# A change to a kernel

A Trainium2 kernel in Tile. Each change is traced through the code before it is run; then its result is given, and at the end why.

## The inputs

From the reference program:

~~~python
D_MODEL = 1024
BATCH = 1
SEQ = 512
DEPTH = 2
GRID_W = 64
CTX_LEN = 256
N_MIXERS = 3
EPS = 1e-6
N_HEADS = 16
N_KV_HEADS = 4
HEAD_DIM = D_MODEL // N_HEADS
Q_PER_KV = N_HEADS // N_KV_HEADS
QKV_DIM = (N_HEADS + 2 * N_KV_HEADS) * HEAD_DIM
ROPE_THETA = 10000.0
Q_BLOCK = 128
POOL_WINDOWS = (2, 4, 8, 16)
POOL_GROUP = D_MODEL // len(POOL_WINDOWS)
SSM_D_INNER = 2 * D_MODEL
SSM_HEAD_DIM = 64
SSM_HEADS = SSM_D_INNER // SSM_HEAD_DIM
SSM_GROUPS = 4
SSM_HPG = SSM_HEADS // SSM_GROUPS
SSM_STATE = 128
SSM_CONV = 4
SSM_CHUNK = 128
SSM_GN = SSM_GROUPS * SSM_STATE
SSM_CONV_DIM = SSM_D_INNER + 2 * SSM_GN
SSM_IN_DIM = SSM_D_INNER + SSM_CONV_DIM + 2 * SSM_HEADS
DT_MIN = 0.001
DT_MAX = 0.1
MOE_GROUPS = 4
MOE_EXPERTS_PER_GROUP = 8
MOE_EXPERTS = MOE_GROUPS * MOE_EXPERTS_PER_GROUP
MOE_TOPK = 2
MOE_HIDDEN = 512
MOE_BLOCK = 256
N_ATTN_LAYERS = (DEPTH + 2) // N_MIXERS
N_POOL_LAYERS = (DEPTH + 1) // N_MIXERS
N_SSM_LAYERS = DEPTH // N_MIXERS
~~~

The reference program's inputs, by name, type and shape:

~~~text
x: float32 [1, 512, 1024]
c: float32 [1, 1024]
ctx: float32 [1, 256, 1024]
c_ctx: float32 [1024]
w_ada: float32 [2, 1024, 6144]
b_ada: float32 [2, 6144]
norm_mix_g: float32 [2, 1024]
norm_ffn_g: float32 [2, 1024]
final_norm_g: float32 [1024]
attn_w_qkv: float32 [1, 1024, 1536]
attn_w_o: float32 [1, 1024, 1024]
attn_q_norm_g: float32 [1, 64]
attn_k_norm_g: float32 [1, 64]
pool_w: float32 [1, 4, 256, 256]
pool_scale: float32 [1, 1024]
ssm_w_in: float32 [0, 1024, 5184]
ssm_conv_w: float32 [0, 4, 3072]
ssm_conv_b: float32 [0, 3072]
ssm_dt_bias: float32 [0, 2, 32]
ssm_a_log: float32 [0, 2, 32]
ssm_d: float32 [0, 2, 32]
ssm_norm_g: float32 [0, 2048]
ssm_w_out: float32 [0, 2048, 1024]
moe_w_router_group: float32 [2, 1024, 4]
moe_w_router_expert: float32 [2, 1024, 32]
moe_w_gate_up: float32 [2, 32, 1024, 1024]
moe_w_down: float32 [2, 32, 512, 1024]
~~~

## The kernel

This version passes the check below. Parts that the changes do not touch are left out, as marked.

~~~python
from collections import deque
from contextlib import ExitStack, nullcontext
import numpy as np
import concourse.bass as bass
import concourse.tile as tile
from concourse import bacc, mybir
from concourse.bass import ds
from concourse.bass_utils import run_bass_kernel_spmd
F32 = mybir.dt.float32
F32R = mybir.dt.float32r
BF16 = mybir.dt.bfloat16
I32 = mybir.dt.int32
AF = mybir.ActivationFunctionType
ALU = mybir.AluOpType
AX = mybir.AxisListType.X
PSUM = bass.MemoryType.PSUM
D = 1024
KD = D // 128
SEQ = 512
NT = SEQ // 128
CTX = 256
NC_ = CTX // 128
NKEY = SEQ + CTX
# ... lines 24 to 28 left out
NE = 32
NG = 4
EPG = NE // NG
NPAIR = NE // 2
CAP = 64
GRID_W = 64
WINDOWS = (2, 4, 8, 16)
# ... lines 36 to 42 stand in the diff
               ("thr", 8), ("edge", 4 * 16), ("cos", NT * HD), ("sin", NT * HD)):
    _C[_n] = (_off, _off + _w)
    _off += _w
NCONST = _off
def make_consts():
# ... lines 48 to 54 left out
    put("iota", np.arange(SEQ)[None] + 1)
# ... lines 56 to 61 left out
    edge = [np.float32(w) / (np.minimum(t + w // 2, SEQ) - np.maximum(t - w // 2, 0)).astype(np.float32) for w in WINDOWS]
    put("edge", np.concatenate(edge)[None])
    nf = HD // 4
    inv = (np.float32(10000.0) ** (-np.arange(nf, dtype=np.float32) / np.float32(nf))).astype(np.float32)
# ... lines 66 to 74 left out
class Stream:
# ... lines 76 to 80 left out
    def add(self, src, shape):
        self.todo.append((src, shape))
    def fill(self, limit=None):
        if limit is not None:
            self.limit = limit
        while self.todo and self.out < self.limit:
            src, shape = self.todo.popleft()
# ... lines 88 to 101 left out
    def __init__(self, pool, bufs, names=None):
        self.pool, self.bufs, self.names = pool, bufs, names or {}
    def tile(self, shape, dt, tag=None, name=None, bufs=None):
        tag = self.names.get(tag, tag)
        return self.pool.tile(shape, dt, tag=tag, name=name, bufs=self.bufs[tag])
class Fixed:
    def __init__(self, banks):
        self.tiles = {t: [banks.tile([128, 512], F32, tag=t, name="f" + t) for _ in range(n)] for t, n in banks.bufs.items()}
        self.n = dict.fromkeys(self.tiles, 0)
    def tile(self, shape, dt, tag=None, name=None, bufs=None):
        self.n[tag] += 1
        return self.tiles[tag][self.n[tag] % len(self.tiles[tag])]
class Kernel:
    def __init__(self, tc, a, out, stop=None):
        self.tc, self.nc, self.a, self.out, self.stop = tc, tc.nc, a, out, stop
    def build(self):
        tc, nc, a = self.tc, self.nc, self.a
        with ExitStack() as es:
            self.es = es
            pool = lambda s, name, bufs=1, **k: s.enter_context(tc.tile_pool(name=name, bufs=bufs, **k))
            self.pool = pool
            self.cp = pool(es, "const")
            self.sm = pool(es, "small", 2)
# ... lines 125 to 129 left out
                self.attention_layer(sa)
            if self.stop == "attn":
                return self.dump_x()
# ... lines 133 to 141 stand in the diff
                        unit()
                    return self.dump_x()
                self.pool_layer(comb)
                if self.stop == "pool":
                    return self.dump_x()
                self.route()
# ... lines 148 to 151 left out
    def load_x(self):
        self.xt = [self.big([128, 2, D], F32, "x") for _ in range(2)]
        for j in range(NT):
            self.nc.sync.dma_start(self.x(j), self.a["x"][j * 128:(j + 1) * 128])
    def x(self, j):
        return self.xt[j // 2][:, j % 2]
    def load_consts(self):
# ... lines 159 to 165 left out
        self.xc = self.big([128, NC_, D], F32, "xc")
# ... lines 167 to 171 left out
        self.tcol, self.w32, self.w4, self.thr, self.edge = g("tcol"), g("w32"), g("w4"), g("thr"), g("edge")
        self.tri_b = cp.tile([128, 128], BF16, name="tri_b")
        self.ones_b = cp.tile([128, 128], BF16, name="ones_b")
        nc.vector.memset(self.ones_b, 1.0)
        self.cols = cp.tile([128, 48], F32, name="cols")
        self.AB = {}
        self.biases = [cp.tile([128, 512], F32, name=f"bias{i}") for i in range(2)]
        for t in self.biases:
            nc.gpsimd.memset(t, 0.0)
        self.gates = [cp.tile([128, 512], F32, name=f"gates{i}") for i in range(2)]
    def load_late_consts(self):
        n = self.cst.shape[1]
        self.nc.sync.dma_start(self.cst[:, 128:], self.a["consts"][:, 128:n])
    def plan_stream(self):
        a = self.a
        st = self.st = Stream(self.nc, self.s8)
        def ada(i, b, ks=range(KD)):
            for k in ks:
                st.add(a["w_ada"][i][k * 128:(k + 1) * 128, b * 2048:(b + 1) * 2048], [128, 2048])
        def cols(w, n):
            for h in range(2):
                st.add(w[h * 512:(h + 1) * 512, n * 512:(n + 1) * 512].rearrange("(k p) n -> p k n", p=128), [128, 4, 512])
        ada(0, 0)
        cols(a["attn_w_qkv"], 2)
        cols(a["attn_w_qkv"], 0)
# ... lines 197 to 207 stand in the diff
                    st.add(a["moe_w_gate_up"][i, e, q * 256:(q + 1) * 256].rearrange("(k p) n -> p k n", p=128), [128, 2, D])
        def down(i, p):
            for q in range(2):
# ... lines 211 to 221 stand in the diff
        p = ps.tile([128, 512], F32, tag="tr", name="pc")
        nc.tensor.transpose(p[:, :48], self.rowsA, self.ident[:48, :48])
        nc.vector.tensor_copy(self.cols, p[:, :48])
        self.cond = self.cp.tile([128, KD, 32], F32, name="cond")
# ... lines 226 to 235 stand in the diff
        for c in range(2 if i == b == 0 else 1):
            nc.sync.dma_start(self.ada_b.rearrange("(j c) n -> j c n", c=32)[:, c], bias)
    def ada_part(self):
        nc = self.nc
        k, j = divmod(self.ada_k, 4)
        if j == 0:
            self.ada_w = self.st.get()
        nc.tensor.matmul(self.ada_ps[32 * j:32 * j + 32], self.cond[:, k], self.ada_w[:, j * 512:(j + 1) * 512],
                         start=(k == 0), stop=(k == KD - 1), tile_position=(0, 32 * j))
        if j == 3:
            self.st.done()
        self.ada_k += 1
        if self.ada_k == 4 * KD:
            self.ada_rows = self.sm.tile([128, 512], F32, name="ada_rows", bufs=1)
            nc.vector.tensor_add(self.ada_rows, self.ada_ps, self.ada_b)
    def ada_some(self, n, to_end=False):
        for _ in range(n):
            i, b, k = next(self.ada, (0, 0, None))
            if k is None:
                return
            if k == 0:
                self.ada_begin(self.ps, i, b)
            if k < 4 * KD:
                self.ada_part()
            if k == 4 * KD - 1 and not to_end:
                return
            if k == 4 * KD:
                self.ada_end(self.ps3)
    def ada_end(self, ps, tag="tr"):
        nc = self.nc
        i, b = self.ada_ib
        rows = self.ada_rows
        if b:
            q = slice(64 * (b - 1), 64 * b)
            nc.vector.tensor_copy(self.gates[i][q], rows[q])
        p = ps.tile([128, 512], F32, tag=tag, name="pa")
        pv = p.rearrange("p (n j c) -> p n j c", n=4, c=32)
        for n in range(4):
            nc.tensor.transpose(p[:, n * 128:(n + 1) * 128], rows[:, n * 128:(n + 1) * 128], self.ident)
        gains = {1: self.cols[:, 16 + 8 * i:24 + 8 * i], 4: self.cols[:, 32 + 8 * i:40 + 8 * i]}
        tv = lambda z: z.rearrange("p (j n) -> p n j", j=2)
        for m in (2 * b, 2 * b + 1):
            if m in (2, 5):
                continue
            for cond in range(2 if (i == 0 and m < 2) else 1):
                t = self.cp.tile([128, KD], F32, name=f"mod{i}{m}{cond}")
                j0 = 2 * (m % 2)
                src = pv[:, :, j0:j0 + 2, cond]
                if m in gains:
                    nc.vector.scalar_tensor_tensor(tv(t), src, 1.0, tv(gains[m]), op0=ALU.add, op1=ALU.mult)
                else:
                    nc.vector.tensor_copy(tv(t), src)
                self.AB[i, m, cond] = t
    def row_bcast(self, bank, i, m, g):
        nc = self.nc
        for h in range(2):
            j = (0 if m == 2 else 2) + h
            p = bank("tr")
            nc.tensor.matmul(p, self.ident[:, 32 * j:32 * j + 1].to_broadcast([128, 128]), self.gates[i], start=True, stop=True)
            nc.vector.tensor_copy(g[:, h * 512:(h + 1) * 512], p)
    def rstd_of(self, ss, n, d, name, fill=None):
        nc, sm = self.nc, self.sm
        v = sm.tile([128, n], F32, name=name + "v")
        nc.vector.tensor_scalar(v, ss, 1.0 / d, EPS, op0=ALU.mult, op1=ALU.add)
        r = sm.tile([128, n], F32, name=name + "r")
        nc.scalar.activation(r, v, AF.Sqrt)
        if fill:
            fill()
        nc.vector.reciprocal(r, r)
        t = sm.tile([128, n], F32, name=name + "t")
        nc.vector.tensor_mul(t, r, r)
        nc.vector.tensor_mul(t, t, v)
        nc.vector.tensor_scalar(t, t, -0.5, 1.5, op0=ALU.mult, op1=ALU.add)
        nc.vector.tensor_mul(r, r, t)
        return r
    def sumsq(self, xs, outs):
        nc = self.nc
        ss = self.sm.tile([128, len(xs)], F32, name="ss")
        for j, x in enumerate(xs):
            junk = outs[j]
# ... lines 316 to 320 left out
    def big(self, shape, dt, name):
        return self.s8.tile(shape, dt, tag="s8", name=name)
    def split(self, w, hi, lo, eng=None):
        self.nc.scalar.activation(hi, w, AF.Copy)
        (eng or self.nc.vector).tensor_tensor(lo, w, hi.bitcast(F32), op=ALU.subtract)
# ... lines 326 to 345 left out
    def attention_layer(self, sa):
# ... lines 347 to 351 left out
        self.ps = Banks(pool(sa, "psA", 1, space=PSUM), {"o": 1, "ada": 1}, {"lg": "ada"})
        with ExitStack() as s1:
            self.ps3 = Banks(pool(s1, "psP", 1, space=PSUM), {"mm": 3, "tr": 3})
            self.project(s1)
        self.ps3 = Banks(pool(sa, "psS", 1, space=PSUM), {"S": 2, "PT": 2}, {"tr": "PT"})
        self.pp = pool(sa, "P", 2)
        self.attend()
    def project(self, s1):
        nc, a, st, pool, sm, ps, ps3 = self.nc, self.a, self.st, self.pool, self.sm, self.ps, self.ps3
        ap = self.ap
# ... lines 362 to 368 stand in the diff
        st.fill(KD + 2)
        st.limit = 3
        nc.sync.dma_start(rope.rearrange("p a t d -> p (a t d)"), a["consts"][:, _C["cos"][0]:_C["sin"][1]])
# ... lines 372 to 375 left out
        xn = [self.big([128, 2, D], F32, "xn") for _ in range(3)]
        xnj = lambda j: xn[j // 2][:, j % 2]
        def square(js, n, eng, ss):
            x, o = self.xc[:, js[n] - NT] if js[n] >= NT else self.x(js[n]), xnj(js[n])
            if eng is nc.scalar:
                nc.scalar.activation(o, x, AF.Square, accum_out=ss[:, n:n + 1])
# ... lines 382 to 390 left out
        ss = sm.tile([128, 2], F32, name="ss2")
# ... lines 392 to 400 left out
                p = ps3.tile([128, 512], F32, tag="tr", name="ph")
# ... lines 402 to 408 left out
        def h_make(cond, k):
            tg = f"q{k % 3 + 1}"
            h32 = tp.tile([128, 512], F32, tag=tg, bufs=2, name="h32")
            if cond == 0:
# ... lines 413 to 415 left out
                hi, lo = (hT[z, k // 4][:, k % 4] for z in range(2))
            else:
                hi, lo = (hT[z, 2][:, k:k + 2].rearrange("p k t -> p (k t)") for z in range(2))
# ... lines 419 to 426 left out
        for _ in range(4 * KD):
            self.ada_part()
        js = range(NT)
        ss = sm.tile([128, NT], F32, name="ss4")
        square(js, 0, nc.scalar, ss)
        self.ada_end(ps3)
        for part in range(2):
# ... lines 434 to 441 left out
        for _ in range(4):
# ... lines 443 to 445 left out
        for j, eng in enumerate((nc.scalar, nc.gpsimd, nc.vector, nc.gpsimd)):
# ... lines 447 to 457 left out
        def turned(ch, j, p, meanwhile):
            nh, tab = (8, tabs["q"]) if ch < 2 else (NKV, tabs["k"])
            w = nh * HD
            sq = tp.tile([128, 512], F32, tag="q2", name="sq", bufs=2)
# ... lines 462 to 466 left out
            ss = sm.tile([128, nh], F32, name=f"ssh{nh}")
# ... lines 468 to 497 left out
                pt = self.ps3.tile([128, 512], F32, tag="tr", name="pqt")
# ... lines 499 to 555 left out
        self.last = lambda: place(*hl)
        self.ada_some(16)
    def attend(self):
        nc, st, sm, ps, ps3 = self.nc, self.st, self.sm, self.ps, self.ps3
# ... lines 560 to 590 left out
        def values(n, cs):
            kp, qt, gp, _ = steps[n]
# ... lines 593 to 611 left out
        for n in range(N + 3):
            if n < N:
                if n % (N // 2) == 0:
                    for part in range(2):
                        self.ohl[n // (N // 2), part] = self.big([128, 4, SEQ], F32R, "ohl")
                scores(n)
            if 0 < n <= N:
                d = [turn(n - 1, c2) for c2 in range(2)]
                nc.scalar.activation(*d[0], AF.Copy)
            if n < N:
# ... lines 622 to 628 stand in the diff
                d = turn(n - 1, 2)
                (nc.vector.tensor_copy if n % 2 else nc.scalar.copy)(*d)
            if n == 4:
                self.last()
            if n == N - 4:
                self.ada_some(999, True)
# ... lines 635 to 658 left out
        fw = self.fw = self.big([128, 2, D], F32, "fw")
        last = None
        for j in range(NT):
            p = self.out_product(j, w2)
            if j == 0:
                self.row_bcast(self.bank, 0, 5, fw[:, 0])
            if last:
                last()
            self.out_add(1, j, p)
            y, yT = (self.pp.tile([128, D], F32, tag="P", name="y") for _ in range(2))
            nc.scalar.activation(yT[:, 512:], self.x(j)[:, 512:], AF.Square, accum_out=self.ssh[1][:, j:j + 1])
            ss = sm.tile([128, 1], F32, name="ss1")
            nc.vector.tensor_add(ss, self.ssh[0][:, j:j + 1], self.ssh[1][:, j:j + 1])
# ... lines 672 to 678 stand in the diff
        return (self.ps if tag == "lg" else self.ps3).tile([128, 512], F32, tag=tag, name="pb")
    def prepare_out(self):
        self.gw = self.big([128, 2, D], F32, "gw")
        self.row_bcast(self.bank, 0, 2, self.gw[:, 0])
        self.nc.sync.dma_start(self.gw[:, 1], self.a["w_router"][0].rearrange("p k n -> p (k n)"))
    def prepare_route(self):
        self.router(0, self.gw[:, 1])
# ... lines 686 to 695 left out
    def router(self, i, dst):
        nc = self.nc
        w = dst.rearrange("p (k n) -> p k n", n=128)
        A, B = self.AB[i, 4, 0], self.AB[i, 3, 0]
        p = self.bank("tr")
        for k in range(KD):
            nc.tensor.matmul(p[:, :128], B[:, k:k + 1].to_broadcast([128, 128]), w[:, k], start=(k == 0), stop=(k == KD - 1))
        self.bw = self.sm.tile([128, NG + NE], F32, name="bw", bufs=1)
        nc.vector.tensor_copy(self.bw, p[:, :NG + NE])
        nc.vector.tensor_tensor(w, w, A[:, :, None].to_broadcast([128, KD, 128]), op=ALU.mult)
        self.wr = w
    def norm_begin(self):
        self.parts = [[self.big([128, 2, D], F32R, "xnp") for _ in range(2)] for _ in range(2)]
        self.L = self.sm.tile([128, NT, NG + NE], F32, name="L", bufs=1)
        self.lg = self.bank("lg")
    def split_norm(self, j, y, eng):
# ... lines 712 to 734 stand in the diff
        L = self.L
        G = L[:, :, 0:NG]
# ... lines 737 to 744 stand in the diff
        og = t([NT, NG], "og")
        first(og, G, m4, self.w4, NG)
        v.tensor_scalar(og, og, -1.0, BIG, op0=ALU.add, op1=ALU.mult)
        le = t([NT, NE], "le")
        for j in range(NT):
            v.tensor_tensor(le[:, j].rearrange("p (g e) -> p g e", g=NG), L[:, j, NG:].rearrange("p (g e) -> p g e", g=NG),
                            b(og[:, j], EPG), op=ALU.add)
        oh, top = [], []
        for c in range(2):
            top.append(t([NT], f"v{c}"))
            v.tensor_reduce(top[c], le, axis=AX, op=ALU.max)
            oh.append(t([NT, NE], f"oh{c}"))
# ... lines 757 to 770 stand in the diff
        thr = t([8], "thr")
        nr = t([1], "nr")
        v.tensor_scalar(thr, self.thr, cnt, None, op0=ALU.is_lt)
        v.tensor_reduce(nr, thr, axis=AX, op=ALU.add)
        self.rounds = t([1], "rounds", I32)
        v.tensor_copy(self.rounds, nr)
        rk = self.rk = t([NT, NE], "rk")
        v.scalar_tensor_tensor(rk.rearrange("p a b -> p (a b)"), pr[:, :NT * NE], 1.0, M.rearrange("p a b -> p (a b)"),
                               op0=ALU.add, op1=ALU.mult)
        self.oh, self.top, self.m4, self.pr, self.M = oh, top, m4, pr, M
    def shares(self):
        nc, mp, v = self.nc, self.mp, self.nc.vector
        t = lambda shape, name, dt=F32: mp.tile([128] + shape, dt, name="r_" + name)
        G, top = self.L[:, :, 0:NG], self.top
        pg = t([NT, NG], "pg")
        v.tensor_tensor(pg, G, self.m4[:, :, None].to_broadcast([128, NT, NG]), op=ALU.subtract)
        nc.scalar.activation(pg, pg, AF.Exp)
        gate = t([NT], "gate")
        v.tensor_reduce(gate, pg, axis=AX, op=ALU.add)
# ... lines 790 to 795 left out
        v.tensor_scalar(den, e2, 1.0, None, op0=ALU.add)
# ... lines 797 to 801 left out
        v.tensor_tensor(whl[:, 1], w, whl[:, 0].bitcast(F32), op=ALU.subtract)
        return whl
    def slots(self):
        nc, mp, pm, v = self.nc, self.mp, self.pm, self.nc.vector
# ... lines 806 to 812 stand in the diff
            rc = t([NT], f"rc{c}")
            v.tensor_reduce(rc, tmp, axis=AX, op=ALU.add)
# ... lines 815 to 821 stand in the diff
                nc.tensor.matmul(pw[:, :3 * NE], ro[:, c, j], rhs[:, c, j].rearrange("p a b -> p (a b)"), start=(n == 0), stop=(n == 7))
                n += 1
        sl = t([3, NE], "sl")
        v.tensor_copy(sl.rearrange("p a b -> p (a b)"), pw[:, :3 * NE])
        self.sinv, self.sw = t([NPAIR], "sinv"), t([NPAIR], "sw")
        for e in range(2):
            q = slice(64 * e, 64 * e + 64)
            v.tensor_copy(self.sinv[q], sl[q, 0, e::2])
            v.tensor_tensor(self.sw[q], sl[q, 1, e::2], sl[q, 2, e::2], op=ALU.add)
    def gather(self, i, k, OH, n, xe):
        nc, pm = self.nc, self.pm
# ... lines 833 to 840 stand in the diff
        if k % 2:
            nc.vector.tensor_scalar(xe, p[:, :n], A[:, k:k + 1], B[:, k:k + 1], op0=ALU.mult, op1=ALU.add)
        else:
            nc.scalar.activation(xe, p[:, :n], AF.Identity, bias=B[:, k:k + 1], scale=A[:, k:k + 1])
    def up(self, xe, off, weights, before=lambda k: None, after=lambda k: None):
        nc, mp, pm = self.nc, self.mp, self.pm
        pg = pm.tile([128, 512], F32, tag="g", name="pgate")
        pu = pm.tile([128, 512], F32, tag="u", name="pup")
        for k in range(KD):
            before(k)
            w = weights(k)
            for h, p in enumerate((pg, pu)):
                for e in range(2):
                    nc.tensor.matmul(p[64 * e:64 * e + 64], xe(k)[:, off + 64 * e:off + 64 * e + 64],
                                     w[e][:, h * 512:(h + 1) * 512], start=(k == 0), stop=(k == KD - 1), tile_position=(0, 64 * e))
            after(k)
        s = mp.tile([128, 512], F32, name="silu")
        nc.scalar.activation(s, pg, AF.Silu)
        act = mp.tile([128, 512], F32, name="act")
        nc.vector.tensor_mul(act, s, pu)
        return act
    def turn_act(self, act):
        nc, mp, pm = self.nc, self.mp, self.pm
        pt = pm.tile([128, 512], F32, tag="t", name="paT")
        for j in range(4):
            nc.tensor.transpose(pt[:, j * 128:(j + 1) * 128], act[:, j * 128:(j + 1) * 128], self.ident)
        aT = mp.tile([128, 4, 128], F32, name="aT")
        nc.scalar.activation(aT.rearrange("p a b -> p (a b)"), pt, AF.Copy)
        return aT
    def down(self, aT, weights, w, gf, after=lambda k: None):
        nc, mp, pm = self.nc, self.mp, self.pm
        py = [pm.tile([128, 512], F32, tag="y", name="py") for _ in range(2)]
        for j in range(4):
            wd = weights(j)
            for h in range(2):
                for e in range(2):
                    nc.tensor.matmul(py[h][64 * e:64 * e + 64], aT[:, j, 64 * e:64 * e + 64], wd[e][:, h * 512:(h + 1) * 512],
# ... lines 878 to 896 stand in the diff
            xs = self.x(j)[:, h * 512:(h + 1) * 512]
            nc.vector.tensor_add(xs, xs, p)
        return [lambda j=j, h=h: unit(j, h) for h in range(2) for j in range(NT)]
    def overflow(self, i, gf):
        nc, tc, mp, a = self.nc, self.tc, self.mp, self.a
        rko = mp.tile([128, NT, NE], F32, name="rko")
        wtok = mp.tile([128, 2, NT, NE], F32, name="wtok")
        banks, self.pm = self.pm, Fixed(self.pm)
        pm = self.pm
        wts = [self.big([128, 2, D], F32, "wo") for _ in range(2)]
        nc.vector.tensor_copy(rko, self.rk)
        n = nc.values_load(self.rounds[0:1, 0:1], min_val=0, max_val=8,
                           skip_runtime_bounds_check_because="a count of at most 8 thresholds")
        with tc.For_i(0, n, 1):
# ... lines 911 to 918 left out
            with tc.For_i(0, NPAIR, 1) as p:
# ... lines 920 to 929 left out
                pw = pm.tile([128, 512], F32, tag="t", name="pwo")
# ... lines 931 to 938 left out
                xe = self.big([128, KD, 128], F32, "xeo")
# ... lines 940 to 945 left out
                act = self.up(lambda k: xe[:, k], 0, lambda k: load("moe_w_gate_up", k))
                y = self.down(self.turn_act(act), lambda k: load("moe_w_down", k), w, gf)
                for unit in self.combine(y, s[:, 4:5]):
                    unit()
        self.pm = banks
    def one_hot(self, g):
        nc = self.nc
        OH = self.big([128, NT, 512], F32R, "OH")
        for j in range(NT):
            nc.vector.tensor_tensor(OH[:, j].rearrange("p (e s) -> p e s", e=8),
# ... lines 956 to 961 stand in the diff
        xe, G, comb = {}, deque(), deque()
        def gathers(g):
            OH = self.one_hot(g)
            def unit(k):
                if k % 4 == 0:
                    xe[g, k // 4] = self.big([128, 4, 512], F32, "xe")
                self.gather(i, k, OH, 512, xe[g, k // 4][:, k % 4])
            G.extend((g, k, unit) for k in range(KD))
        def some(q):
            if q:
                g, k, unit = q.popleft()
                unit(k)
        def combs(n):
            for _ in range(n):
                if comb:
                    comb.popleft()()
        hold = {}
        def weights(k):
# ... lines 980 to 1021 stand in the diff
        gw = self.gw = self.big([128, 2, D], F32, "gw")
        psc = self.big([128, D], F32, "psc")
        pw = self.pw = self.big([128, 8, 256], F32, "pw")
        nc.sync.dma_start(gw[:, 1], a["w_router"][1].rearrange("p k n -> p (k n)"))
# ... lines 1026 to 1032 stand in the diff
            nc.gpsimd.tensor_tensor(pw[:, 2 * g:2 * g + 2], pw[:, 2 * g:2 * g + 2],
# ... lines 1034 to 1046 stand in the diff
            if eng is None:
                nc.scalar.activation(outs[j], self.x(j), AF.Copy, scale=r[:, j:j + 1])
            else:
                eng.tensor_scalar(outs[j], self.x(j), r[:, j:j + 1], 0.0, op0=ALU.mult, op1=ALU.add)
    def pool_layer(self, comb):
# ... lines 1052 to 1059 stand in the diff
            ab = self.big([128, 3, SEQ + 2 * PAD], F32, "pab")
            h = ab[:, 0]
            nc.gpsimd.memset(h[:, :PAD], 0.0)
            nc.gpsimd.memset(h[:, PAD + SEQ:], 0.0)
            p = pm.tile([128, 512], F32, tag=("y", "c")[k // 2 % 2], name="pt")
            for j in range(NT):
# ... lines 1066 to 1126 stand in the diff
        yield
    def final(self, comb):
        nc = self.nc
        o = [self.big([128, D], F32, "o") for _ in range(NT)]
        r = self.rstd_of(self.squares(comb, o), NT, D, "n4")
        for j in range(NT):
            nc.vector.scalar_tensor_tensor(o[j], self.x(j), r[:, j:j + 1], self.gn, op0=ALU.mult, op1=ALU.mult)
            nc.sync.dma_start(self.out[j * 128:(j + 1) * 128], o[j])
def lay_out(inputs):
# ... lines 1136 to 1143 left out
    wr = np.zeros((2, 128, KD, 128), np.float32)
# ... lines 1145 to 1161 left out
~~~

## The check

Each version is built for the chip and then run in the instruction-level simulator with its race detector on. The run must end, and the outputs must be finite and agree with the reference within bounds. A version can fail by a data race, a semaphore race, a deadlock, NaN or inf, wrong values, a read of memory that it has not written, or a refusal by the build. The simulator fills memory that was never written with NaN and refuses most reads of bytes that still belong to an earlier tile. Tile gives a tile its slot at its first write; tiles of one tag take their slots in the order in which the code first writes them, while other ready work may be reordered; a deadlock over slots is found when the kernel is built.

## Change 1, to the kernel above

~~~diff
--- before.py
+++ after.py
@@ -36,7 +36,9 @@
 EPS = 1e-6
 BIG = 1e30
 S8_SLOTS = 21
-RING = 8
+RING = 9
+ORDER = [x for p in range(1, NPAIR - 1) for x in (("up", p), ("down", p - 1))]
+ORDER = [("up", 0)] + ORDER + [("down", NPAIR - 2), ("up", NPAIR - 1), ("down", NPAIR - 1)]
 _C = {}
 _off = 0
 for _n, _w in (("ident", 128), ("tri", 128), ("iota", SEQ), ("iota2", 128), ("tcol", NT), ("w32", NE), ("w4", NG),
@@ -133,9 +135,10 @@
             with ExitStack() as sm:
                 self.mp = pool(sm, "moe", 1)
                 self.pm = Banks(pool(sm, "psmoe", 1, space=PSUM),
-                                {"g": 1, "u": 1, "t": 1, "y": 2, "ga": 1, "c": 2}, {"tr": "y", "lg": "g"})
+                                {"g": 1, "u": 1, "t": 1, "y": 2, "ga": 1, "c": 2}, {"tr": "y", "lg": "g", "ada": "y"})
                 self.bank = lambda tag: self.pm.tile([128, 512], F32, tag=tag, name="pb")
-                self.route()
+                self.ada_begin(self.pm, 1, 1)
+                self.route(28)
                 comb = self.moe(0, self.prepare_pool())
                 if self.stop == "moe0":
                     for unit in comb:
@@ -197,11 +200,11 @@
         cols(a["attn_w_qkv"], 1)
         ada(0, 1)
         ada(0, 2)
-        for b in range(3):
-            ada(1, b)
+        ada(1, 0)
         for n in range(2):
             for h in range(2):
                 st.add(a["attn_w_o"][:, 4 * h:4 * h + 4, n * 512:(n + 1) * 512], [128, 4, 512])
+        ada(1, 1)
         def up(i, p):
             for q in range(4):
                 for e in (2 * p, 2 * p + 1):
@@ -211,11 +214,10 @@
                 for e in (2 * p, 2 * p + 1):
                     st.add(a["moe_w_down"][i, e, q * 256:(q + 1) * 256].rearrange("(k p) n -> p k n", p=128), [128, 2, D])
         for i in range(2):
-            for p in range(NPAIR + 1):
-                if p < NPAIR:
-                    up(i, p)
-                if p:
-                    down(i, p - 1)
+            for part, p in ORDER:
+                (up if part == "up" else down)(i, p)
+            if i == 0:
+                ada(1, 2)
     def cond_columns(self, ps):
         nc = self.nc
         nc.scalar.activation(self.rowsA[0:16], self.rowsA[0:16], AF.Silu)
@@ -226,10 +228,10 @@
         nc.vector.memset(self.cond, 0.0)
         for c in range(2):
             nc.vector.tensor_copy(self.cond[:, :, c], self.cols[:, 8 * c:8 * c + 8])
-    def ada_begin(self, ps, i, b):
+    def ada_begin(self, ps, i, b, tag="ada"):
         nc = self.nc
         self.ada_ib = i, b
-        self.ada_ps = ps.tile([128, 512], F32, tag="ada", name="ada_ps")
+        self.ada_ps = ps.tile([128, 512], F32, tag=tag, name="ada_ps")
         self.ada_k = 0
         self.ada_b = self.biases[(3 * i + b) % 2]
         bias = self.a["b_ada"][i, b * 2048:(b + 1) * 2048].rearrange("(j n) -> j n", j=4)
@@ -362,7 +364,7 @@
         tp = pool(s1, "tmpA", 1)
         rope = self.big([128, 2, NT, HD], F32, "rope")
         gq = ap.tile([128, 2, HD], F32, name="gq")
-        self.ada = iter([(i, b, k) for i, b in ((0, 1), (0, 2), (1, 0), (1, 1), (1, 2)) for k in range(4 * KD + 1)])
+        self.ada = iter([(i, b, k) for i, b in ((0, 1), (0, 2), (1, 0)) for k in range(4 * KD + 1)])
         self.ada_begin(ps, 0, 0)
         st.fill(KD)
         self.load_x()
@@ -622,7 +624,7 @@
                 expo(n)
             if 0 < n <= N:
                 nc.vector.tensor_copy(*d[1])
-            self.ada_some(4 + n % 2)
+            self.ada_some(2)
             if n >= 3:
                 values(n - 2 if n % 2 else n - 3, range(3) if n % 2 else range(3, 6))
             if 0 < n <= N:
@@ -672,7 +674,9 @@
             r = self.rstd_of(ss, 1, D, "n1")
             nc.vector.tensor_scalar(y, self.x(j), r, None, op0=ALU.mult)
             self.split_norm(j, y, nc.gpsimd)
-            last = lambda j=j, y=y, yT=yT: self.logits(j, y, yT)
+            def last(j=j, y=y, yT=yT):
+                self.turn_norm(y, yT)
+                self.logits(j, yT)
         last()
         st.fill(9)
     def bank(self, tag):
@@ -712,23 +716,24 @@
         hi, lo = (self.parts[z][j // 2][:, j % 2] for z in range(2))
         self.nc.scalar.activation(hi, y, AF.Copy)
         eng.tensor_tensor(lo, y, hi.bitcast(F32), op=ALU.subtract)
-    def logits(self, j, y, yT):
-        nc = self.nc
-        yT = yT.rearrange("p (k t) -> p k t", t=128)
+    def turn_norm(self, y, yT, tag="tr"):
+        nc = self.nc
         for h in range(2):
-            p = self.bank("tr")
+            p = self.bank(tag)
             for k in range(4):
                 nc.tensor.transpose(p[:, k * 128:(k + 1) * 128], y[:, (4 * h + k) * 128:(4 * h + k + 1) * 128], self.ident)
-            d = yT[:, 4 * h:4 * h + 4].rearrange("p k t -> p (k t)")
+            d = yT[:, h * 512:(h + 1) * 512]
             if h == 0:
                 nc.scalar.activation(d, p, AF.Copy)
             else:
                 nc.vector.tensor_copy(d, p)
+    def logits(self, j, yT):
+        nc = self.nc
         p = self.lg[:, j * 128:(j + 1) * 128]
         for k in range(KD):
-            nc.tensor.matmul(p, yT[:, k], self.wr[:, k], start=(k == 0), stop=(k == KD - 1))
+            nc.tensor.matmul(p, yT[:, k * 128:(k + 1) * 128], self.wr[:, k], start=(k == 0), stop=(k == KD - 1))
         nc.vector.tensor_tensor(self.L[:, j], p[:, :NG + NE], self.bw, op=ALU.add)
-    def route(self):
+    def route(self, ada=0):
         nc, mp, pm, v = self.nc, self.mp, self.pm, self.nc.vector
         t = lambda shape, name, dt=F32: mp.tile([128] + shape, dt, name="r_" + name)
         b = lambda z, n: z.unsqueeze(len(z.shape)).to_broadcast(list(z.shape) + [n])
@@ -737,8 +742,8 @@
         m4 = t([NT], "m4")
         v.tensor_reduce(m4, G, axis=AX, op=ALU.max)
         def first(oh, src, best, order, n):
-            v.tensor_tensor(oh, src, b(best, n), op=ALU.is_ge)
-            v.tensor_tensor(oh, oh, order[:, None, :].to_broadcast([128, NT, n]), op=ALU.mult)
+            for j in range(NT):
+                v.scalar_tensor_tensor(oh[:, j], src[:, j], best[:, j:j + 1], order, op0=ALU.is_ge, op1=ALU.mult)
             s = t([NT], f"s{n}")
             v.tensor_reduce(s, oh, axis=AX, op=ALU.max)
             v.tensor_tensor(oh, oh, b(s, n), op=ALU.is_equal)
@@ -757,14 +762,14 @@
             first(oh[c], le, top[c], self.w32, NE)
             if c == 0:
                 v.scalar_tensor_tensor(le, oh[0], -BIG, le, op0=ALU.mult, op1=ALU.add)
-        M = t([NT, NE], "M")
+        M = t([NT, NE], "M", BF16)
         v.tensor_add(M, oh[0], oh[1])
-        Mb = t([NT, NE], "Mb", BF16)
-        v.tensor_copy(Mb, M)
+        for _ in range(ada):
+            self.ada_part()
         pr = pm.tile([128, 512], F32, tag="u", name="pr")
         for j in range(NT + 1):
             for z in range(min(j + 1, NT)):
-                nc.tensor.matmul(pr[:, j * NE:(j + 1) * NE], self.tri_b if z == j else self.ones_b, Mb[:, z],
+                nc.tensor.matmul(pr[:, j * NE:(j + 1) * NE], self.tri_b if z == j else self.ones_b, M[:, z],
                                  start=(z == 0), stop=(z == min(j, NT - 1)))
         cnt = t([1], "cnt")
         v.tensor_reduce(cnt, pr[:, NT * NE:(NT + 1) * NE], axis=AX, op=ALU.max)
@@ -806,7 +811,9 @@
         t = lambda shape, name, dt=F32: mp.tile([128] + shape, dt, name="r_" + name)
         b = lambda z, n: z.unsqueeze(len(z.shape)).to_broadcast(list(z.shape) + [n])
         oh, rk, whl = self.oh, self.rk, self.shares()
-        ro, rhs = self.big([128, 2, NT, 128], F32R, "ro"), self.big([128, 2, NT, 3, NE], F32R, "rhs")
+        yield
+        both = self.big([128, 2, NT, 128 + 3 * NE], F32R, "ro")
+        ro, rhs = both[:, :, :, :128], both[:, :, :, 128:].rearrange("p c j (z e) -> p c j z e", z=3)
         tmp = t([NT, NE], "tmp")
         for c in range(2):
             v.tensor_mul(tmp, oh[c], rk)
@@ -815,7 +822,8 @@
             v.tensor_tensor(ro[:, c], self.iota2[:, None, :].to_broadcast([128, NT, 128]), b(rc, 128), op=ALU.is_equal)
             for z, src in enumerate((self.tcol, whl[:, 0, c].bitcast(F32), whl[:, 1, c].bitcast(F32))):
                 v.tensor_tensor(rhs[:, c, :, z], oh[c], b(src, NE), op=ALU.mult)
-        pw = pm.tile([128, 512], F32, tag="t", name="pw")
+            yield
+        pw = pm.tile([128, 512], F32, tag="c", name="pw")
         n = 0
         for c in range(2):
             for j in range(NT):
@@ -833,8 +841,8 @@
         A, B = self.AB[i, 4, 0], self.AB[i, 3, 0]
         p = pm.tile([128, 512], F32, tag="t" if k % 2 else "ga", name="pga")
         z = 0
-        for part in range(2):
-            for j in range(NT):
+        for j in range(NT):
+            for part in range(2):
                 nc.tensor.matmul(p[:, :n], self.parts[part][j // 2][:, j % 2, k * 128:(k + 1) * 128], OH[:, j], start=(z == 0),
                                  stop=(z == 2 * NT - 1))
                 z += 1
@@ -878,19 +886,21 @@
                                      start=(j == 0), stop=(j == 3), tile_position=(0, 64 * e))
             after(j)
         y = self.big([128, 2, D], F32R, "y")
+        t = [mp.tile([128, 512], F32, name="yt", bufs=2) for _ in range(2)]
         for h in range(2):
             q = slice(h * 512, (h + 1) * 512)
-            t = mp.tile([128, 512], F32, name="yt", bufs=2)
-            nc.vector.scalar_tensor_tensor(t, py[h], w, gf[:, q], op0=ALU.mult, op1=ALU.mult)
-            nc.scalar.activation(y[:, 0, q], t, AF.Copy)
-            nc.vector.tensor_tensor(y[:, 1, q], t, y[:, 0, q].bitcast(F32), op=ALU.subtract)
+            nc.vector.scalar_tensor_tensor(t[h], py[h], w, gf[:, q], op0=ALU.mult, op1=ALU.mult)
+            nc.scalar.activation(y[:, 0, q], t[h], AF.Copy)
+        for h in range(2):
+            q = slice(h * 512, (h + 1) * 512)
+            nc.vector.tensor_tensor(y[:, 1, q], t[h], y[:, 0, q].bitcast(F32), op=ALU.subtract)
         return y
-    def combine(self, y, inv):
+    def combine(self, y, inv, tags=("c",)):
         nc, mp, pm = self.nc, self.mp, self.pm
         P = mp.tile([128, SEQ], F32R, name="scat", bufs=2)
         nc.vector.tensor_scalar(P, self.iota, inv, None, op0=ALU.is_equal)
         def unit(j, h):
-            p = pm.tile([128, 512], F32, tag="c", name="pc")
+            p = pm.tile([128, 512], F32, tag=tags[j % len(tags)], name="pc")
             for part in range(2):
                 nc.tensor.matmul(p, P[:, j * 128:(j + 1) * 128], y[:, part, h * 512:(h + 1) * 512], start=(part == 0),
                                  stop=(part == 1))
@@ -956,6 +966,14 @@
                                     self.iota[:, None, 0:CAP].to_broadcast([128, 8, CAP]),
                                     self.rk[:, j, 8 * g:8 * g + 8, None].to_broadcast([128, 8, CAP]), op=ALU.is_equal)
         return OH
+    def early(self, i):
+        if i == 0:
+            for _ in range(4):
+                self.ada_part()
+            yield
+            self.ada_end(self.pm)
+        yield
+        yield from self.slots()
     def moe(self, i, late=None):
         nc, mp, pm, st = self.nc, self.mp, self.pm, self.st
         gf = self.fw[:, 0]
@@ -980,42 +998,52 @@
             if k % 2 == 0:
                 hold[0] = [st.get(), st.get()]
             return hold[0][0][:, k % 2], hold[0][1][:, k % 2]
+        self.overflow(i, gf)
         gathers(0)
-        self.overflow(i, gf)
+        early = self.early(i)
+        next(early)
         st.limit = RING
-        aT = None
-        for p in range(NPAIR + 1):
-            if p < NPAIR:
+        aT, act = {}, None
+        for part, p in ORDER:
+            if part == "up":
                 g = p // 4
                 def before(k):
                     while G and G[0][0] == g and G[0][1] <= k + 1:
                         some(G)
                 def after(k):
+                    if p == 0:
+                        next(early, None)
                     if k % 2:
                         st.done(2)
                         combs(2)
                         if p % 4 == 3 and k >= 5:
                             some(G)
-                act = self.up(lambda k: xe[g, k // 4][:, k % 4], (p % 4) * 128, weights, before, after)
-            if p == 0:
-                self.slots()
-            if p in (NPAIR - 3, NPAIR - 1):
-                next(late, None)
-            if p % 4 == 2 and p < NPAIR - 2:
-                gathers(p // 4 + 1)
-            if p < NPAIR:
-                combs(8)
-            if p:
+                act = (p, self.up(lambda k: xe[g, k // 4][:, k % 4], (p % 4) * 128, weights, before, after))
+                if p == 0:
+                    for _ in early:
+                        pass
+                    aT[0] = self.turn_act(act[1])
+                if p % 4 == 2 and p < NPAIR - 2:
+                    gathers(g + 1)
+                if p in (NPAIR - 3, NPAIR - 2):
+                    next(late, None)
+                if p == NPAIR - 1:
+                    nc.scalar.activation(self.sm.tile([128, 1], F32, name="warm", bufs=1), self.rk[:, 0, 0:1], AF.Sqrt)
+            else:
                 def after_down(j):
                     if j % 2:
                         st.done(2)
                         some(G)
-                        if p == NPAIR:
+                        if p == NPAIR - 1:
                             combs(4)
-                y = self.down(aT, weights, self.sw[:, p - 1:p], gf, after_down)
-                comb.extend(self.combine(y, self.sinv[:, p - 1:p]))
-            if p < NPAIR:
-                aT = self.turn_act(act)
+                if p not in aT:
+                    aT[p] = self.turn_act(act[1])
+                if p < NPAIR - 1:
+                    combs(8)
+                y = self.down(aT.pop(p), weights, self.sw[:, p:p + 1], gf, after_down)
+                comb.extend(self.combine(y, self.sinv[:, p:p + 1], ("c",) if p < NPAIR - 1 else ("c", "g", "c", "u")))
+            if part == "down" and act[0] > p:
+                aT[act[0]] = self.turn_act(act[1])
         return comb
     def prepare_pool(self):
         nc, a = self.nc, self.a
@@ -1026,7 +1054,6 @@
         nc.sync.dma_start(psc, bcast_rows(a["pool_scale"], D))
         nc.sync.dma_start(pw, a["pool_w"].rearrange("g (k p) n -> p (g k) n", p=128))
         yield
-        self.router(1, gw[:, 1])
         self.row_bcast(self.bank, 1, 2, gw[:, 0])
         nc.gpsimd.tensor_tensor(psc, psc, gw[:, 0], op=ALU.mult)
         for g in range(4):
@@ -1034,13 +1061,15 @@
                                     psc[:, None, g * 256:(g + 1) * 256].to_broadcast([128, 2, 256]), op=ALU.mult)
     def squares(self, comb, outs):
         nc = self.nc
-        ss = self.sm.tile([128, NT], F32, name="ss4")
-        while comb:
-            comb.popleft()()
-            j = NT - len(comb) - 1
-            if j >= 0:
-                nc.scalar.activation(outs[j], self.x(j), AF.Square, accum_out=ss[:, j:j + 1])
-        return ss
+        ss = [self.sm.tile([128, NT], F32, name=f"sq{h}") for h in range(2)]
+        for h in range(2):
+            q = slice(h * 512, (h + 1) * 512)
+            for j in range(NT):
+                while len(comb) >= NT * (2 - h) - j:
+                    comb.popleft()()
+                nc.scalar.activation(outs[j][:, q], self.x(j)[:, q], AF.Square, accum_out=ss[h][:, j:j + 1])
+        nc.vector.tensor_add(ss[0], ss[0], ss[1])
+        return ss[0]
     def scaled(self, r, outs):
         nc = self.nc
         for j, eng in enumerate((nc.vector, None, nc.vector, nc.gpsimd)):
@@ -1052,8 +1081,13 @@
         nc, mp, pm, st, sm, pw = self.nc, self.mp, self.pm, self.st, self.sm, self.pw
         xn = [self.big([128, 2, D], F32, "xn") for _ in range(2)]
         xnj = [xn[j // 2][:, j % 2] for j in range(NT)]
-        self.scaled(self.rstd_of(self.squares(comb, xnj), NT, D, "n4"), xnj)
-        diff = [self.big([128, 4, SEQ], F32, "diff") for _ in range(2)]
+        ss = self.squares(comb, xnj)
+        self.ada_begin(pm, 1, 2, "ga")
+        def ada(n):
+            for _ in range(4 * n):
+                self.ada_part()
+        ada(1)
+        self.scaled(self.rstd_of(ss, NT, D, "n4"), xnj)
         PAD = 16
         A, B = self.AB[1, 1, 0], self.AB[1, 0, 0]
         def turned(k):
@@ -1066,61 +1100,94 @@
                 nc.tensor.transpose(p[:, j * 128:(j + 1) * 128], xnj[j][:, k * 128:(k + 1) * 128], self.ident)
             nc.scalar.activation(h[:, PAD:PAD + SEQ], p, AF.Identity, bias=B[:, k:k + 1], scale=A[:, k:k + 1])
             return ab
-        def pooled(k, ab, eng):
+        cur, diff = {}, {}
+        def sums(k, ab, eng):
             g = k // 2
-            win = WINDOWS[g]
-            h, cur, other = (ab[:, z] for z in range(3))
-            eng.tensor_tensor(cur[:, 1:], h[:, 1:], h[:, :-1], op=ALU.add)
+            h, c, other = (ab[:, z] for z in range(3))
+            eng.tensor_tensor(c[:, 1:], h[:, 1:], h[:, :-1], op=ALU.add)
             w, lo, hi = 2, 1, SEQ + 2 * PAD
-            while w < win:
+            while w < WINDOWS[g]:
                 o = w // 2
-                eng.tensor_tensor(other[:, lo + o:hi - o], cur[:, lo:hi - 2 * o], cur[:, lo + 2 * o:hi], op=ALU.add)
-                cur, other, w, lo, hi = other, cur, 2 * w, lo + o, hi - o
+                eng.tensor_tensor(other[:, lo + o:hi - o], c[:, lo:hi - 2 * o], c[:, lo + 2 * o:hi], op=ALU.add)
+                c, other, w, lo, hi = other, c, 2 * w, lo + o, hi - o
             for e, t0 in ((0, PAD), (8, PAD + SEQ - 8)):
-                eng.tensor_tensor(cur[:, t0:t0 + 8], cur[:, t0:t0 + 8], self.edge[:, 16 * g + e:16 * g + e + 8], op=ALU.mult)
-            nc.vector.scalar_tensor_tensor(diff[k // 4][:, k % 4], cur[:, PAD:PAD + SEQ], 1.0 / win, h[:, PAD:PAD + SEQ],
-                                           op0=ALU.mult, op1=ALU.subtract)
+                eng.tensor_tensor(c[:, t0:t0 + 8], c[:, t0:t0 + 8], self.edge[:, 16 * g + e:16 * g + e + 8], op=ALU.mult)
+            cur[k] = c, other
+        def less(k, ab):
+            q = slice(PAD, PAD + SEQ)
+            c, diff[k] = cur.pop(k)
+            nc.vector.scalar_tensor_tensor(diff[k][:, q], c[:, q], 1.0 / WINDOWS[k // 2], ab[:, 0, q], op0=ALU.mult,
+                                           op1=ALU.subtract)
         def project(g):
+            ps = []
             for jj in range(2):
-                p = pm.tile([128, 2, 256], F32, tag=("g", "u")[jj], name="pp")
+                p = pm.tile([128, 2, 256], F32, tag=(("g", "u"), ("y", "t"))[g % 2][jj], name="pp")
                 for j in range(2):
                     for z in range(2):
-                        nc.tensor.matmul(p[:, j], diff[g // 2][:, (2 * g + z) % 4, (2 * jj + j) * 128:(2 * jj + j + 1) * 128],
+                        nc.tensor.matmul(p[:, j], diff[2 * g + z][:, PAD + (2 * jj + j) * 128:PAD + (2 * jj + j + 1) * 128],
                                          pw[:, 2 * g + z], start=(z == 0), stop=(z == 1))
-                xs = self.xt[jj][:, :, g * 256:(g + 1) * 256]
-                nc.vector.tensor_add(xs, xs, p)
+                ps.append(p)
+            return g, ps
+        ss = sm.tile([128, NT, 4], F32, name="ss16")
+        def added(g, ps):
+            q = slice(g * 256, (g + 1) * 256)
+            for jj in range(2):
+                xs = self.xt[jj][:, :, q]
+                nc.vector.tensor_add(xs, xs, ps[jj])
+                for j in (2 * jj, 2 * jj + 1):
+                    junk = mp.tile([128, 256], F32, name="yt", bufs=2)
+                    nc.scalar.activation(junk, self.x(j)[:, q], AF.Square, accum_out=ss[:, j, g:g + 1])
         ab = {}
-        for k in (7, 0, 1, 5):
+        for k in (7, 0, 1, 6, 5):
             ab[k] = turned(k)
-        pooled(0, ab.pop(0), nc.vector)
-        pooled(1, ab.pop(1), nc.vector)
-        for k in (2, 3, 4, 6):
+        ada(2)
+        sums(7, ab[7], nc.gpsimd)
+        sums(5, ab[5], nc.gpsimd)
+        for k in (0, 1):
+            sums(k, ab[k], nc.vector)
+            less(k, ab.pop(k))
+        p0 = project(0)
+        for k in (4, 3):
             ab[k] = turned(k)
-        project(0)
-        for k in (2, 3, 4, 6):
-            pooled(k, ab.pop(k), nc.vector)
-            if k == 3:
-                project(1)
-        pooled(7, ab.pop(7), nc.gpsimd)
-        pooled(5, ab.pop(5), nc.gpsimd)
-        project(2)
-        project(3)
+        ada(2)
+        sums(3, ab[3], nc.gpsimd)
+        sums(6, ab[6], nc.vector)
+        less(6, ab.pop(6))
+        less(7, ab.pop(7))
+        added(*p0)
+        p3 = project(3)
+        ab[2] = turned(2)
+        ada(2)
+        sums(4, ab[4], nc.vector)
+        less(4, ab.pop(4))
+        less(5, ab.pop(5))
+        added(*p3)
+        p2 = project(2)
+        ada(1)
+        self.ada_end(pm, "c")
+        self.router(1, self.gw[:, 1])
+        sums(2, ab[2], nc.vector)
+        less(2, ab.pop(2))
+        less(3, ab.pop(3))
+        p1 = project(1)
+        self.fw1 = self.big([128, 2, D], F32, "fw")
+        added(*p2)
+        added(*p1)
         self.norm_begin()
-        ss = sm.tile([128, NT], F32, name="ss4")
+        st4 = sm.tile([128, NT], F32, name="ss4")
+        nc.vector.tensor_reduce(st4, ss, axis=AX, op=ALU.add)
         nt = [self.big([128, 2, D], F32, "nt") for _ in range(NT)]
+        y, yT = [z[:, 0] for z in nt], [z[:, 1] for z in nt]
+        self.scaled(self.rstd_of(st4, NT, D, "n4"), y)
         for j in range(NT):
-            if j % 2 == 0:
-                nc.scalar.activation(nt[j][:, 0], self.x(j), AF.Square, accum_out=ss[:, j:j + 1])
-            else:
-                nc.vector.scalar_tensor_tensor(nt[j][:, 0], self.x(j), 1.0, self.x(j), op0=ALU.mult, op1=ALU.mult,
-                                               accum_out=ss[:, j:j + 1])
-        self.scaled(self.rstd_of(ss, NT, D, "n4"), [nt[j][:, 0] for j in range(NT)])
+            self.turn_norm(y[j], yT[j], ("tr", "c")[j % 2])
+            if j:
+                self.logits(j - 1, yT[j - 1])
+        self.logits(NT - 1, yT[NT - 1])
+        self.row_bcast(self.bank, 1, 5, self.fw1[:, 0])
         for j in range(NT):
-            self.logits(j, nt[j][:, 0], nt[j][:, 1])
-        for j in range(NT):
-            self.split_norm(j, nt[j][:, 0], nc.gpsimd)
-        self.fw = self.big([128, 2, D], F32, "fw")
-        self.row_bcast(self.bank, 1, 5, self.fw[:, 0])
+            self.split_norm(j, y[j], nc.gpsimd)
+        self.fw = self.fw1
     def prepare_final(self):
         self.gn = self.big([128, D], F32, "gn")
         self.nc.sync.dma_start(self.gn, bcast_rows(self.a["final_norm_g"], D))
~~~

### Trace

1. Hunks in order.
- Constants: `RING` 8 to 9; `ORDER` lists 32 entries: up 0, then (up p, down p-1) for p = 1..14, then down 14, up 15, down 15.
- MoE setup: bank map gains `"ada": "y"`; `ada_begin(self.pm, 1, 1)`; `route(28)`.
- Stream plan: (1,1) moves after `attn_w_o`, (1,2) goes between the two layers' expert weights, experts follow `ORDER`.
- `ada_begin` gains `tag`; the attention iterator loses (1,1) and (1,2); `ada_some(2)` per step.
- `logits` is split into `turn_norm` and `logits`.
- `route`: `first` is fused per block; `M` becomes bf16; 28 `ada_part` calls precede `pr`.
- `slots` becomes a generator with one joint `both` tile; `pw` moves to tag "c".
- `gather` swaps its loops; `down` splits its tail; `combine` takes tags.
- `early` is new; `moe` moves `overflow` before `gathers(0)` and follows `ORDER`.
- `prepare_pool` drops `router`; `squares` works by halves; `pool_layer` is rewritten with (1,2) on tag "ga".

2. `ORDER`: does every pair get one up and one down, the up first? `range(1, 15)` gives ups 1..14 and downs 0..13; the ends add up 0, down 14, up 15 and down 15. That is 16 of each, and each up precedes its down. The stream enqueues through the same list that `moe` walks, so the two orders agree.

3. Stream order of the conditioning weights. Is (1,1) got where it is queued? The attention iterator takes (0,1), (0,2), (1,0); `attn_w_o` comes next, then (1,1). `ada_part` calls `st.get()` at j == 0, so 28 calls in `route` take k = 0..6 and the 4 in `early` take k = 7. That makes 8 tiles for `KD` = 8, before pair 0's `up`. The count fits: 28 + 4 = 32 = 4 * KD. For (1,2), `pool_layer` runs `ada(1)`, `ada(2)`, `ada(2)`, `ada(2)`, `ada(1)` = 8 blocks, after layer 0's experts, as queued.

4. Does attention finish its shorter list? N - 4 still runs `ada_some(999, True)`. With `to_end` true the early return is skipped, so the iterator is drained there. A rate of 2 only leaves more for that call.

5. Bias rows: (1,0) uses `biases[3 % 2]` = 1, (1,1) uses `biases[4 % 2]` = 0, (1,2) uses `biases[5 % 2]` = 1. (0,2) used buffer 0 and was added into its `ada_rows` before. Tile orders the rewrites by access history.

6. `route`: is bf16 exact for `M`? Its entries are 0 or 1, and `M` is later multiplied into an fp32 `rk`, so nothing is lost. The fused `first` gives (src >= best) * order per j; `best[:, j:j + 1]` is a [128,1] scalar and `order` a [128,n] tensor, the same product as the two removed lines.

7. PSUM banks of the MoE pool: {g 1, u 1, t 1, y 2, ga 1, c 2} is 8 banks, all of PSUM. `ada_begin(self.pm, 1, 1)` asks for tag "ada", which `Banks.tile` maps to "y". Its first writes are the 28 matmuls in `route`. So `ada_ps` takes one of the two "y" slots there. Its last reader is `nc.vector.tensor_add(self.ada_rows, self.ada_ps, self.ada_b)`, reached when `self.ada_k == 4 * KD`, in the 32nd call. After `route(28)` the count stands at 28, so the tile is still live, one slot of "y" gone.

8. What runs between call 28 and call 32? In `moe(0, ...)` the new order is `self.overflow(i, gf)`, `gathers(0)`, `early = self.early(i)`, `next(early)`. The last four `ada_part` calls sit in `early`, hence after `overflow` in the code.

9. Does `overflow` need both "y" slots? It does `banks, self.pm = self.pm, Fixed(self.pm)`, and `Fixed` makes `n` tiles for each tag of `banks.bufs`, so two for "y". Inside `with tc.For_i(0, n, 1)` and the inner loop, `self.down(...)` does `py = [pm.tile([128, 512], F32, tag="y", ...) for _ in range(2)]`. `Fixed.tile` counts n = 1 then 2, giving indexes 1 and 0: two distinct tiles. Matmuls write `py[0]` and `py[1]`, and both are read by `scalar_tensor_tensor`. So both fixed "y" tiles get a first write in the loop and are live there together.

10. Adding up: `ada_ps` plus two fixed tiles is three live tiles for a tag with two slots. The first fixed tile takes the free slot. The second waits for a release. Can the first fixed one release sooner? In each trip of the loop body the matmuls write both before either is read, so neither can make way for the other. Can `ada_ps` release sooner? Its release depends on all its accessors, among them the four matmuls and the add written after the loop. Could those be scheduled before the loop? The loop's blocks lie between them in code order, and the whole kernel runs under `tc.manual_schedule()`, in which each engine keeps the written order and a `For_i` keeps its place. A release that only work behind the loop can bring is therefore unreachable from within it.

11. Does the run-time trip count spare it? `n` comes from `values_load`, 0 to 8, but slots are assigned when the kernel is built, whatever n turns out to be. Did the earlier order have this hold? There (1,1) was finished in attention, in the attention pool's "ada" bank, and `pr` and the logits bank have finished their uses before `overflow`; no "y" tile outlived `route`. The hold is new.

12. Remaining places, briefly. The other "y" users in `route`'s neighbourhood: `row_bcast` and `router` through "tr" come later, in `prepare_pool` or `pool_layer`. `slots` now takes `pw` from "c", two slots, before any `combine` unit runs, since `comb` is empty in layer 0's first `up`. In `early(1)` no `ada_part` runs, so layer 1's `overflow` finds both "y" slots free once `project(3)`'s readers and the transposes finish.

13. Another check: `both[:, :, :, 128:]` holds 96 columns, split as z = 3 by 32; 2 * 4 * 224 = 1792 fp32, within a 2048-element slot. `less` writes `diff[k]` into `other`, the third plane of `ab`, distinct from `c` and `h`; the tile lives on until `project` reads it. `turn_act` is called once per pair: after down p, `act[0] > p` turns p + 1, except for 15, which its own down turns. `squares` by halves pops until NT * (2 - h) - j - 1 remain, so the unit (j, h) is done before its square.

14. Weighing: the routing and stream changes hold together by the counts above. The certain fault is the "y" slot held by `ada_ps` across the overflow loop, which wants both slots; its release stands behind that loop. It is met at build time, before any value is computed. The forecast is a slot deadlock found when the kernel is built.

Verdict before the run: it deadlocks (chance of passing: 6 in 100).

### Result

The version deadlocked.

~~~text
DeadlockException: Deadlock detected!
Tile fy_3740 (needed by I-3754, BassTileLoopBlock from kernel.py::920) is waiting for a slot of tag 'y' of pool 'psmoe' (bufs=2); only 1 of that tag's slots is held (by ada_ps_3626), but this control-flow block can't start until as many are free as its body uses.
If the tiles on a line above must be live at the same time, raise bufs= for their tag or give some of them another tag.
  line 1226, in kernel: nc = program(a)
  line 1221, in program: with tile.TileContext(nc) as tc:
~~~

## Trying a fix

Step 10 found it: `ada_ps_3626` holds one of the two `y` slots while loop block `I-3754` needs both, hence the wait of `fy_3740`. All 32 parts belong in `route`, so the final add frees the bank; `ada_end`, which needs only `ada_rows`, may stay behind `overflow`.

~~~diff
--- before.py
+++ after.py
@@ -139,5 +139,5 @@
                 self.bank = lambda tag: self.pm.tile([128, 512], F32, tag=tag, name="pb")
                 self.ada_begin(self.pm, 1, 1)
-                self.route(28)
+                self.route(32)
                 comb = self.moe(0, self.prepare_pool())
                 if self.stop == "moe0":
@@ -969,6 +969,4 @@
     def early(self, i):
         if i == 0:
-            for _ in range(4):
-                self.ada_part()
             yield
             self.ada_end(self.pm)
~~~

The 32nd part adds `ada_ps` into `ada_rows` before `overflow`, so both `y` slots can be free; the stream still yields eight tiles before pair 0. The tile left across the loop is `ada_rows`, in the small pool. The remaining risk is a hidden fault: with nine ring tiles, the second norm in `pool_layer` counts 2 + 1 + 1 + 9 + 4 + 4 = 21 slots, exactly `S8_SLOTS`. Passing is likelier than not. Chance of passing: 72 in 100.

The patched version read memory that it had not written, or went out of bounds.

~~~text
RuntimeError: Attempt to read data for sbuf tensor gates1_84 (id: 15) accessed memory that's partially uninitialized
~~~

### A second try, on top of the first

The first try's cause held: the build and the overflow loop now pass, and a fault shows that the deadlock hid. `gates1_84` is `self.gates[1]`. `ada_end` fills 64 rows per block: (1,1) rows 0 to 63, (1,2) rows 64 to 127. The change moved (1,2) into `pool_layer`, yet `prepare_pool` still runs `row_bcast(self.bank, 1, 2, ...)` during `moe(0)`, whose matmul takes all 128 partitions of `self.gates[i]`. Its one-hot column gives rows 64 to 127 weight zero, but they are unwritten, and zero times NaN is NaN. A repair can make those rows finite. A memset beside the tile does so, as already done for the biases, and avoids a 64-row matmul. The `row_bcast` calls for block (1,2), m = 5, and layer 1's `router` already follow the last `ada_end`.

~~~diff
--- before.py
+++ after.py
@@ -183,4 +183,5 @@
             nc.gpsimd.memset(t, 0.0)
         self.gates = [cp.tile([128, 512], F32, name=f"gates{i}") for i in range(2)]
+        nc.gpsimd.memset(self.gates[1], 0.0)
     def load_late_consts(self):
         n = self.cst.shape[1]
~~~

Rows 64 to 127 are zero when `prepare_pool` reads them, so the broadcast picks rows 0 and 32 exactly; `ada_end` overwrites the upper half before m = 5 is read. The memset touches an existing tile and adds no slot. Tile orders it before both copies. What remains is a later fault in the rewritten `pool_layer`, which this run may not have reached; its counts and plane bounds recount well. Chance of passing: 86 in 100.

The patched version passed the check.

The pass bears out both causes; the patched version was not run on a chip. The patch cures both faults. It gives up the change's split of 28 and 4: all 32 parts now precede `pr`, none follows `overflow`. In layer 0 `next(early)` stops at a bare `yield` and could go. "The `row_bcast` calls" for m = 5 are one call, with two matmuls.

## Why change 1 failed

The deciding rule is the build's own, as the message puts it: this control-flow block starts only when as many slots of tag `y` are free as its body uses, here both. The run-time trip count plays no part. Before the change, block (1,1) was summed in attention's own "ada" bank, so no accumulator stood open when `overflow` began.

The second fault has another rule: a matmul reads every partition of its operands. The message is about that read of unwritten rows, and a zero weight would not have stopped a NaN in them. What protected `prepare_pool` before was order. Attention drained (1,1) and (1,2), so both halves of `self.gates[1]` were written before the broadcast.

On a chip. The build stops while the instructions are being ordered, so no program exists and nothing reaches a chip.

The trace in hindsight. Steps 7 to 10 decided it. The result settles the doubts of steps 10 and 11.

Step 10, "The first fixed tile takes the free slot", is false: the whole block waits until both slots are free, and only `ada_ps` holds one.

Step 12, "before any `combine` unit runs", is false: `overflow` calls `self.combine` earlier in the code, on fixed "c" tiles. Its "once `project(3)`'s readers and the transposes finish" is incomplete: `project(1)` and the `row_bcast` of (1, 5) use "y" later.

Step 13, "except for 15", omits pair 0, turned right after its own up. Its "the third plane of `ab`" is false for windows 4 and 16: an odd number of swaps in `sums` leaves `other` on the second plane, still distinct from `c` and `h`.

The trace also missed the read of the unwritten half of `self.gates[1]`. Step 1 lists the move of (1,2), and step 3 counts its parts, but neither asks who reads its rows in between.

The counts of 32 calls, 8 banks and 1792 elements hold on recounting.

To carry over. When a tile is used on both sides of a Tile control-flow block and its later use cannot be scheduled before the block, as under `tc.manual_schedule()` here, count its slot together with every slot of that tag the block's body uses, whatever the trip count. If the sum exceeds `bufs`, move the tile's last use before the block, raise `bufs` or give it another tag. When a producer is moved later, list the readers of each part of what it writes.
